# A change to a kernel

A Trainium2 kernel in raw Bass. Each change is traced through the code before it is run; then its result is given, and at the end why.

## The inputs

From the reference program:

~~~python
D_MODEL = 1024
BATCH = 1
SEQ = 256
DEPTH = 1
GRID_W = 64
CTX_LEN = 256
HEAD_DIM = 64
ATTN_HEADS = 8
ATTN_KV_HEADS = 2
GQA_GROUP = ATTN_HEADS // ATTN_KV_HEADS
RET_HEADS = 8
ATTN_WIDTH = ATTN_HEADS * HEAD_DIM
KV_WIDTH = ATTN_KV_HEADS * HEAD_DIM
RET_WIDTH = RET_HEADS * HEAD_DIM
MIX_WIDTH = ATTN_WIDTH + RET_WIDTH
IN_PROJ_WIDTH = ATTN_WIDTH + 2 * KV_WIDTH + 4 * RET_WIDTH
SPLITS = (ATTN_WIDTH, ATTN_WIDTH + KV_WIDTH, ATTN_WIDTH + 2 * KV_WIDTH,
          ATTN_WIDTH + 2 * KV_WIDTH + RET_WIDTH, ATTN_WIDTH + 2 * KV_WIDTH + 2 * RET_WIDTH,
          ATTN_WIDTH + 2 * KV_WIDTH + 3 * RET_WIDTH)
FFN_HIDDEN = -(-8 * D_MODEL // (3 * 256)) * 256
N_MOD = 6
QBLOCK = 128
RET_CHUNK = 128
ROPE_BASE = 10000.0
ATTN_SCALE = HEAD_DIM ** -0.5
EPS = 1e-6
D_MIX = D_MODEL
HGRN_W = D_MIX // 2
CONV_W = D_MIX - HGRN_W
HGRN_HEADS = 4
HGRN_DV = HGRN_W // HGRN_HEADS
HGRN_DK = 128
HGRN_F = HGRN_HEADS * HGRN_DK
CONV_GROUPS = 8
CONV_K = 3
CHUNK = 64
def setup_inputs(seed=0):
    out = dict(first_inputs(seed))
    for name, value in second_inputs(seed + 1).items():
        if name != "x":
            out[name + "_2"] = value
    return out
def setup_inputs(seed=0):
    import zlib
    import numpy as np
    out = dict(_drawn_inputs(seed))
    spreads = {}
    factors = {'g_post_mix': 2.733,
     'g_post_ffn': 2.841,
     'q_norm_g': 8.0,
     'k_norm_g': 8.0,
     'ffn1_norm_2': 5.902,
     'mix_norm_2': 2.919,
     'lb_param_2': 8.0,
     'hgrn_out_norm_2': 8.0,
     'xattn_norm_2': 8.0,
     'mem_norm_2': 8.0,
     'ffn2_norm_2': 24.046,
     'final_norm_2': 8.085}
    for name, (base, spread) in spreads.items():
        noise = np.random.default_rng([zlib.crc32(name.encode()), seed]).standard_normal(out[name].shape)
        drawn = base * np.exp(spread * noise) if base else spread * noise
        out[name] = __import__('jax').numpy.asarray(drawn.astype(out[name].dtype))
    for name, factor in factors.items():
        out[name] = (out[name] * factor).astype(out[name].dtype)
    return out
~~~

## The kernel

This version passes the check below. Parts that the changes do not touch are left out, as marked.

~~~python
from contextlib import ExitStack
import numpy as np
import concourse.bass as bass
from concourse import mybir
F32 = mybir.dt.float32
F32R = mybir.dt.float32r
I32 = mybir.dt.int32
ALU = mybir.AluOpType
ACT = mybir.ActivationFunctionType
AX = mybir.AxisListType
P = 128
T = 256
TB = T // P
D = 1024
KC = D // P
HD = 64
HEADS = 8
KV_HEADS = 2
GROUP = HEADS // KV_HEADS
PAIRS = HEADS // 2
# ... lines 21 to 29 left out
W_KV = 0
W_IN = W_KV + 8
W_OUT = W_IN + 11
W_UP = [W_OUT + 4, 0, 0]
# ... lines 34 to 36 left out
W_IN2 = W_DN[1] + UP
W_OUT2 = W_IN2 + 14
W_Q = W_OUT2 + 4
W_O = W_Q + 4
W_UP[2] = W_O + 4
W_DN[2] = W_UP[2] + 2 * UP
N_W = W_DN[2] + UP
N_MOD = 24
MOD_A = 8
STREAM = [("w", W_KV)]
for _v in range(W_KV + 1, W_IN):
    STREAM += [("w", _v), ("mod", _v - W_KV - 1)]
STREAM.append(("mod", MOD_A - 1))
IN_MODS = [0, 2, 2, 2, 2, 0, 0, 0, 0, 0, 0]
_m = MOD_A
for _j in range(11):
    STREAM.append(("w", W_IN + _j))
    for _ in range(IN_MODS[_j]):
        STREAM.append(("mod", _m))
        _m += 1
LATE_MODS = 4
STREAM += [("mod", m) for m in range(_m, N_MOD - LATE_MODS)]
STREAM += [("w", W_OUT), ("w", W_OUT + 1), ("mod", N_MOD - 4), ("mod", N_MOD - 3), ("w", W_OUT + 2),
           ("mod", N_MOD - 2), ("mod", N_MOD - 1)]
W_REG = W_OUT + RING
STREAM += [("w", v) for v in range(W_REG, N_W)]
HEAD_UNITS = W_REG + N_MOD
RAW_AT = {unit: u for u, unit in enumerate(STREAM)}
MODS_IN = (MOD_A + sum(IN_MODS)) // 2
# ... lines 66 to 72 stand in the diff
_at = 0
for _name, _n in [("g_pre_mix", 8), ("g_post_mix", 8), ("g_pre_ffn", 8), ("g_post_ffn", 8), ("b_mod", 48),
                  ("ffn1_norm", 8), ("mix_norm", 8), ("xattn_norm", 8), ("mem_norm", 8), ("ffn2_norm", 8),
                  ("conv_w", 12), ("cond", 16), ("decay_rows", 16), ("decay_pairs", 8), ("qk_gain", 128)]:
    COLS[_name] = (_at, _at + _n)
    _at += _n
N_COLS = _at
CONST1 = {}
_at = 0
for _name, _n in [("fwd_dist", 384), ("bwd_dist", 384), ("from_start", T), ("to_end", T), ("ctx_dist", 4),
                  ("rope_cos", TB * HD), ("rope_sin", TB * HD)]:
    CONST1[_name] = (_at, _at + _n)
    _at += _n
N_CONST1 = _at
def shape_constants():
    i = np.arange(P, dtype=np.float32)
    ident = np.eye(P, dtype=np.float32)
    fixed = np.concatenate([ident, np.ones((P, P), np.float32)], axis=1)
    diff = i[None, :] - i[:, None]
    zero = np.zeros((P, P), np.float32)
    fwd = np.concatenate([zero, np.maximum(diff, 0), P + diff], axis=1)
    bwd = np.concatenate([P - diff, np.maximum(-diff, 0), zero], axis=1)
    t = np.arange(T, dtype=np.float32)
    rows = lambda a: np.broadcast_to(a, (P, a.shape[-1]))
    ctx_dist = np.stack([T - 1 - i, T - 1 - (i + P), i, i + P], axis=1)
    inv = (10000.0 ** (-np.arange(HD // 4, dtype=np.float32) / (HD // 4))).astype(np.float32)
    row, col = np.floor(t / 64), t % 64
    ang = np.concatenate([row[:, None] * inv, col[:, None] * inv], axis=1).astype(np.float32)
    cos, sin = np.cos(ang), np.sin(ang)
# ... lines 102 to 116 left out
class BankPlan:
# ... lines 118 to 124 left out
    def signalled(self, name, bank):
        self.of[name] = (bank, self.fills[bank], self.signals[bank])
        self.fills[bank] += 1
        self.signals[bank] += 1
FIRST_T = [(stage, 2 * half + e) for half in range(2) for stage in ("xT", "ctxT") for e in range(2)]
def plan_banks():
    plan = BankPlan()
    def transposes(stage, n):
        for q in range(n):
            plan.signalled((stage, q), 5 + q % 2)
    def ffn(f):
# ... lines 136 to 138 left out
        for c in range(UP):
            plan.signalled(("gateT", f, c), 6)
        for tb in range(TB):
            for half in range(2):
                plan.streamed(("down", f, tb, half), tb * 2 + half)
    def four_transposes(stage):
        for q in range(4):
            plan.signalled((stage, q), 4 + q)
    four_transposes("memT")
    for c in range(4):
        for tb in range(TB):
            plan.streamed(("kv", c, tb), (c % 2) * 2 + tb)
    plan.streamed("mod_a", 7)
    transposes("keyT", 4)
    for n, name in enumerate(FIRST_T):
        plan.signalled(name, 4 + n % 4)
    for part, banks in [("kr", [0, 1, 2, 3]), ("vr", [4, 5, 6, 0]), ("kava", [1, 2, 3, 4]),
                        ("qa", [5, 6]), ("qr", [0, 1])]:
        for tile, bank in enumerate(banks):
            plan.streamed((part, tile), bank)
    plan.streamed("mod_b", 7)
    plan.signalled("states", 4)
    transposes("krT", 2)
    transposes("kaT", 1)
    transposes("qaT", 2)
    for s in range(2 * HEADS):
        plan.signalled(("scores", s), s % 2)
        if UNIT_STEPS.get(s) == 9:
            for tb in range(TB):
                plan.streamed(("gr", tb), 6 + tb)
        plan.signalled(("probsT", s), 2)
        for c, step in MOD_STEPS.items():
            if step == s:
                plan.signalled(("mod_col", c), 3)
    for q in range(2):
        plan.signalled(("qrT", q), 3)
    plan.streamed(("att", 0), 4)
    plan.streamed(("att", 1), 5)
    plan.streamed(("ret", 0), 6)
    plan.streamed(("ret", 1), 7)
    for r in range(HEADS):
        plan.signalled(("ret_scores", r), 4 + r % 2)
        if r == HEADS - 2:
            plan.signalled(("mod_col", N_MOD // 2 - 2), 3)
    plan.signalled(("mod_col", N_MOD // 2 - 1), 4)
    for c in range(2):
        for tb in range(TB):
            plan.streamed(("mix_out", tb, c), tb * 2 + c)
    for q in range(4):
        plan.signalled(("gain_row", q), 4 + q % 2)
    for q in range(2):
        plan.signalled(("mixT", q), 6 + q)
    four_transposes("ffn0T")
    ffn(0)
    four_transposes("ffn1T")
    ffn(1)
    four_transposes("mix2T")
    for part, banks in [("zf", [0, 1]), ("zq", [2, 3]), ("zi", [0, 1]), ("zc", [2, 3]), ("zu", [0, 1]),
                        ("zb", [2, 3]), ("zg", [0, 1])]:
        for tb, bank in enumerate(banks):
            plan.streamed((part, tb), bank)
    transposes("hqT", 2)
    transposes("hkT", 2)
    for blk in range(TB):
        plan.signalled(("diag", blk), 5 + blk)
    for level in range(LEVELS):
        for blk in range(TB):
            plan.signalled(("decay", level, blk), [4, 7][blk])
            plan.signalled(("pairs", level, blk), 5 + blk)
        for step, name in ((LEVELS - 2, "uT"), (LEVELS - 1, "bT")):
            if level == step:
                plan.signalled(f"{name}0", 6)
                plan.signalled(f"{name}1", 5)
    for blk in range(TB):
        plan.signalled(("decay", LEVELS, blk), [4, 7][blk])
    plan.signalled("cross", 5)
    for blk in range(TB):
        plan.signalled(("hgrn", blk), [4, 7][blk])
    plan.signalled(("mix2oT", 0), 6)
    plan.signalled(("mix2oT", 1), 5)
    for c in range(2):
        for tb in range(TB):
# ... lines 221 to 223 left out
        for tb in range(TB):
            plan.streamed(("mq", tb, c), tb * 2 + c)
    transposes("mqT", 4)
    for h in range(MEM_HEADS):
        for tb in range(TB):
            plan.signalled(("mscores", h, tb), [4, 7][tb])
        plan.signalled(("mprobsT", h), 5 + h % 2)
    for half in range(2):
        for tb in range(TB):
# ... lines 233 to 235 left out
        for tb in range(TB):
# ... lines 237 to 240 left out
def two_blocks_kernel(nc, io):
    plan = plan_banks()
# ... lines 243 to 245 left out
    def sem(name):
        if name not in named:
            named[name] = sems.enter_context(nc.semaphore(name))
        return named[name]
    with sems, stack:
# ... lines 251 to 256 left out
        hT_hi = sb("hT_hi", [P, KC, T], F32R)
        hT_lo = sb("hT_lo", [P, KC, T], F32R)
# ... lines 259 to 311 left out
        decay_arg, decay_mat = carve(at, 384), carve(at + 384, 384)
        decay_mats = [decay_mat]
        q_dec = carve(at + 768, 2, T); q_decayed = carve(at + 1280, 2, T); at += 2048
# ... lines 315 to 320 left out
        decay_mats.append(probs[:, 0, 0:384])
# ... lines 322 to 325 left out
        ctx_decay = sb("ctx_decay", [P, 4, HEADS])
        lg_rows = sb("lg_rows", [P, 16])
        lg_pairs = sb("lg_pairs", [P, 8])
# ... lines 329 to 334 left out
        def c1(name, a=0, b=None):
            lo, hi = CONST1[name]
            return const1[:, lo + a:(lo + b if b is not None else hi)]
# ... lines 338 to 360 left out
        bank = [stack.enter_context(nc.psum_tensor(f"bank{b}", [P, 512], F32)) for b in range(8)]
# ... lines 362 to 377 left out
        def read_out(eng, name):
            b, k, _ = plan.of[name]
            eng.wait_ge(bank_read[b], k + 1)
        def bank_of(name):
            return bank[plan.of[name][0]]
        def full_sem(name):
            return bank_full[plan.of[name][0]]
        def read_sem(name):
            return bank_read[plan.of[name][0]]
# ... lines 387 to 399 left out
        def product_done(eng, name, c):
# ... lines 401 to 403 left out
            last = {"mix_out": W_OUT + 2, "mix2_out": W_OUT2 + 2, "mem_out": W_O + 1}
# ... lines 405 to 442 left out
        def _(pool):
            def low_part(v_slot, u_slot, count):
                pool.wait_ge(hi_ready, count)
                pool.tensor_tensor(w_lo[:, v_slot, :], raw[:, u_slot, :], w_hi[:, v_slot, :].bitcast(F32),
                                   ALU.subtract).then_inc(split_ready, 1)
# ... lines 448 to 454 left out
        def _(act):
# ... lines 456 to 472 left out
            def split_behind(p):
# ... lines 474 to 476 left out
                while n < min(p + 1 + RING, W_IN + 8) and reach(n):
# ... lines 478 to 482 left out
            def norm_stats(src, ready):
# ... lines 484 to 491 left out
                act.activation(rms[:, :], ssq[:, :], ACT.Sqrt, scale=1.0 / D, bias=eps[:, 0:1]).then_inc(sem("norm_rms"), 1)
                act.wait_ge(sem("norm_rstd"), n + 1)
            xn_junk = [rows[:, 0, :]]
            def norm_scale(src, dst):
                act.activation(dst[:, 0, :], src[:, 0, :], ACT.Copy, scale=rstd[:, 0:1]).then_inc(sem("xn_a"), 1)
            def split_T(stage, gain=None, shifted=False, hi=hT_hi, n=4, qs=None, first=0):
                for q in qs or range(n):
                    if shifted:
                        act.wait_ge(sem("full_T"), shifts[0] + 1)
                        act.activation(hi[:, 2 * q:2 * q + 2, :], shift_buf(shifts[0]), ACT.Copy).then_inc(sem("T_hi"), 1)
# ... lines 502 to 504 left out
                    if gain is None:
                        act.activation(hi[:, first + 2 * q:first + 2 * q + 2, :].rearrange("p a t -> p (a t)"), b[:, :], ACT.Copy)\
                            .then_inc(sem("T_hi"), 1)
                    else:
                        act.activation(hi[:, 2 * q, :], b[:, 0:T], ACT.Copy, scale=gain[:, 2 * q:2 * q + 1])
                        act.activation(hi[:, 2 * q + 1, :], b[:, T:2 * T], ACT.Copy, scale=gain[:, 2 * q + 1:2 * q + 2])\
                            .then_inc(sem("T_hi"), 1)
            shifts = [0]
            def copy_out(name, dst, func=ACT.Copy, n=512, scale=1.0):
                act.activation(dst, bank_of(name)[:, 0:n], func, scale=scale).then_inc(read_sem(name), 1)
# ... lines 515 to 518 left out
            act.activation(lg_rows[:, :], col("decay_rows"), ACT.Exp).then_inc(sem("lg_exp"), 1)
            act.activation(lg_pairs[:, :], col("decay_pairs"), ACT.Exp).then_inc(sem("lg_exp"), 1)
# ... lines 521 to 526 left out
            for c in range(4):
# ... lines 528 to 531 left out
                for tb in range(TB):
                    dst = (mem_k if c < 2 else memV)[:, tb, (c % 2) * 512:(c % 2 + 1) * 512]
                    copy_out(("kv", c, tb), dst, scale=rstd_mem[:, tb:tb + 1])
# ... lines 535 to 537 left out
                if c == 2:
                    act.wait_ge(sem("lg_neg"), 2)
                    act.wait_ge(sem("const1_loaded"), 16)
                    for fb in range(2):
                        for jb in range(TB):
                            a = act.activation(ctx_decay[:, 2 * fb + jb, :], lg_rows[:, 8 * fb:8 * fb + 8], ACT.Exp,
                                               scale=c1("ctx_dist", 2 * fb + jb, 2 * fb + jb + 1))
                            a.then_inc(sem("ctx_decay"), 1)
            split_to(W_IN + 1)
            for q in range(4):
                b = filled(act, ("keyT", q))
                act.activation(memKT[:, 2 * q:2 * q + 2, :].rearrange("p a t -> p (a t)"), b[:, :], ACT.Copy)\
                    .then_inc(read_sem(("keyT", q)), 1)
            for n in range(4):
                if n == 2:
                    split_to(W_IN + 2)
                split_T(None, shifted=True, hi=[hT_hi, hcT_hi][n % 2], qs=[2 * (n // 2), 2 * (n // 2) + 1])
            for part, v, n in [("kr", 0, 2), ("vr", 2, 2), ("kava", 4, 1), ("qa", 5, 2), ("qr", 7, 2)]:
                split_to(W_IN + {"kr": 4, "vr": 5, "kava": 6, "qa": 8, "qr": 9}[part])
                used(W_IN + v + n - 1)
# ... lines 558 to 563 left out
                elif part == "kava":
# ... lines 565 to 567 left out
                    act.activation(head_rms[:, 0:8], head_ss[:, 0:8], ACT.Sqrt, scale=1.0 / HD, bias=eps[:, 0:1])\
# ... lines 569 to 572 left out
                else:
                    act.wait_ge(sem("kr_done"), 1)
                    for tb in range(TB):
                        copy_out((part, tb), staged[:, tb, :])
                    act.wait_ge(sem("qa_ss"), 1)
                    act.activation(head_rms[:, :], head_ss[:, :], ACT.Sqrt, scale=1.0 / HD, bias=eps[:, 0:1])\
                        .then_inc(sem("qa_rms"), 1)
            for q in range(2):
                b = filled(act, ("krT", q))
                for e in range(2):
                    half = slice(64 * e, 64 * e + 64)
                    ins = act.activation(krT.rearrange("p (n e) t -> p n e t", e=2)[half, 2 * q:2 * q + 2, e, :],
                                         b[half, :].rearrange("p (n t) -> p n t", t=T), ACT.Copy)
                ins.then_inc(read_sem(("krT", q)), 1)
            b = filled(act, ("kaT", 0))
            for e in range(2):
                half = slice(64 * e, 64 * e + 64)
                ins = act.activation(kaT[half, e, :], b[half, :], ACT.Copy)
            ins.then_inc(read_sem(("kaT", 0)), 1)
            def queries_out(name, dst, qs=(0, 1)):
                for q in qs:
                    b = filled(act, (name, q))
                    act.activation(dst[:, 2 * q:2 * q + 2, :].rearrange("p a t -> p (a t)"), b[:, :], ACT.Copy)\
                        .then_inc(read_sem((name, q)), 1)
            queries_out("qaT", qaT)
            split_to(W_IN + 10)
            def attention_probs(s):
                act.wait_ge(sem("neg_max"), s + 1)
                if s >= 2:
# ... lines 602 to 607 stand in the diff
                b = filled(act, ("probsT", s))
                if s >= 2:
                    act.wait_ge(sem("att_step"), s - 1)
                act.activation(probsT[:, s % 2, :], b[:, :], ACT.Copy).then_inc(read_sem(("probsT", s)), 1)
                if s + 2 < 2 * HEADS:
                    attention_probs(s + 2)
                if s in SPLIT_STEPS:
                    split_to(SPLIT_STEPS[s] + 1)
                if s == GR_STEP:
                    act.wait_ge(sem("rope_done"), 6)
                    used(W_IN + 10)
                    for tb in range(TB):
# ... lines 620 to 637 stand in the diff
            act.wait_ge(sem("att_step"), 2 * HEADS)
            for tb in range(TB):
                act.activation(hT_hi[:, 0:4, tb * P:(tb + 1) * P], bank_of(("att", tb))[:, :].rearrange("p (a t) -> p a t", t=P),
                               ACT.Copy).then_inc(sem("T_hi"), 1)
            for r in range(2, HEADS):
                decays(r)
                if r % 2 == 0:
                    query_decays(r)
                if r in (3, 5):
                    split_to(W_OUT + (r + 1) // 2)
            act.activation(silu_gr[:].rearrange("p a n -> p (a n)"), silu_gr[:].rearrange("p a n -> p (a n)"), ACT.Silu)\
                .then_inc(sem("silu_gr"), 1)
            for tb in range(TB):
                act.wait_ge(sem("ret_centred"), tb + 1)
                act.activation(probs[:, tb, :], xn[:, tb, 512:1024], ACT.Square).then_inc(sem("ret_sq"), 1)
            act.wait_ge(sem("ret_var"), 1)
            act.activation(head_rms[:, :], head_ss[:, :], ACT.Sqrt, scale=1.0 / HD, bias=eps[:, 0:1])\
                .then_inc(sem("ret_rms"), 1)
            split_to(W_OUT + 4)
            split_T("mixT", n=2, first=4)
            for q in range(4):
                b = filled(act, ("gain_row", q))
                act.activation(rows[:, q // 2, (q % 2) * 512:(q % 2 + 1) * 512], b[:, :], ACT.Copy)\
                    .then_inc(read_sem(("gain_row", q)), 1)
            def post_norm(y, name):
                for c in range(2):
                    product_done(act, name, c)
                    copy_out((*name, 0, c), y[:, 0, c * 512:(c + 1) * 512])
# ... lines 666 to 670 left out
            split_to(W_OUT + 4 + RING)
            def ffn(f):
                up, dn = W_UP[f], W_DN[f]
                def silu_gate(c, before):
                    act.wait_ge(split_used, before)
                    for tb in range(TB):
                        act.activation(gate[:, c % 3, tb, :], bank[(c % 3) * 2 + tb][:, 0:256], ACT.Silu,
                                       scale=rstd[:, tb:tb + 1] if f else 1.0)\
                            .then_inc(sem("gate_silu"), 1)
                g0 = plan.of[("gateT", f, 0)][2]
                def gate_hi(c, full, at):
                    act.wait_ge(bank_full[6], full)
                    act.activation(gT_hi[:, at, :] if isinstance(at, slice) else gT_hi[:, bass.ds(at, 2), :],
                                   bank[6][:, :].rearrange("p (a t) -> p a t", t=T), ACT.Copy).then_inc(sem("gateT_hi"), 1)
                split_to(up + RING)
                for c in range(2):
                    split_to(up + 2 * c + 5)
                    silu_gate(c, up + 2 * c + 2)
                    if c:
                        gate_hi(0, g0 + 1, slice(0, 2))
# ... lines 691 to 704 left out
                gate_hi(UP - 1, g0 + UP, slice(2 * UP - 2, 2 * UP))
# ... lines 706 to 731 left out
            act.activation(lb_p[:].rearrange("p a n -> p (a n)"), lb_p[:].rearrange("p a n -> p (a n)"), ACT.Exp)\
                .then_inc(sem("lb_exp"), 1)
            def streamed_out(k, part, dst, func=ACT.Copy):
                split_to(W_IN2 + 2 * k + 2 + RING)
                used(W_IN2 + 2 * k + 1)
                for tb in range(TB):
                    copy_out((part, tb), dst[:, tb, :], func, scale=rstd[:, tb:tb + 1])
            def level_decays(level):
                for blk in range(TB):
# ... lines 741 to 743 left out
                    act.activation(qk_dec[level % 2][:, blk * 512:(blk + 1) * 512], b[:, :], ACT.Exp)\
                        .then_inc(read_sem(("decay", level, blk)), 1)
# ... lines 746 to 754 left out
            for q in range(2):
                b = filled(act, ("hqT", q))
                act.activation(hqT[:, q * 512:(q + 1) * 512], b[:, :], ACT.Copy, scale=P ** -0.5)\
                    .then_inc(read_sem(("hqT", q)), 1)
            for q in range(2):
                b = filled(act, ("hkT", q))
                act.activation(hkT[:, q * 512:(q + 1) * 512], b[:, :], ACT.Copy).then_inc(read_sem(("hkT", q)), 1)
            for step in range(8):
# ... lines 763 to 771 left out
                if step == LEVELS - 1:
                    for j in range(2):
                        b = filled(act, f"uT{j}")
                        act.activation(uT.rearrange("p (c t) -> p c t", t=T + 2)[:, 2 * j:2 * j + 2, 2:T + 2],
                                       b[:, :].rearrange("p (c t) -> p c t", t=T), ACT.Copy).then_inc(read_sem(f"uT{j}"), 1)
            streamed_out(6, "zg", silu_zg, ACT.Silu)
            for j in range(2):
                read_out(act, f"bT{j}")
                act.activation(hT_hi[:, 4 + 2 * j:6 + 2 * j, :], conv[:, 2 * j:2 * j + 2, :], ACT.Copy)\
# ... lines 781 to 787 left out
            act.activation(head_rms[:, 0:8], head_ss[:, 0:8], ACT.Sqrt, scale=1.0 / P, bias=eps[:, 0:1])\
# ... lines 789 to 792 left out
            for c in range(2):
                used(W_Q + 2 * c + 1)
                for tb in range(TB):
                    copy_out(("mq", tb, c), mq[:, tb, c * 512:(c + 1) * 512], scale=rstd[:, tb:tb + 1])
                for q in (2 * c, 2 * c + 1):
                    b = filled(act, ("mqT", q))
                    act.activation(mqT[:, 2 * q:2 * q + 2, :].rearrange("p a t -> p (a t)"), b[:, :], ACT.Copy)\
                        .then_inc(read_sem(("mqT", q)), 1)
            for h in range(MEM_HEADS):
                for tb in range(TB):
# ... lines 803 to 806 left out
                    act.activation(mprobs[:, tb, :], bank_of(("mscores", h, tb))[:, 0:T], ACT.Exp, scale=MEM_HD ** -0.5,
                                   bias=row_max[:, s:s + 1], accum_out=row_sum[:, s:s + 1])\
                        .then_inc(read_sem(("mscores", h, tb)), 1)
# ... lines 810 to 812 left out
                act.activation(mprobsT[:, h % 2, :], b[:, :], ACT.Copy).then_inc(read_sem(("mprobsT", h)), 1)
# ... lines 814 to 820 left out
        def _(dve):
# ... lines 822 to 828 left out
            def norm_stats(src, ready):
# ... lines 830 to 832 left out
                dve.tensor_tensor_reduce(out=junk[0], in0=src[:, 1, :], in1=src[:, 1, :], scale=1.0, scalar=0.0,
# ... lines 834 to 839 left out
            hi_seen = [0]
            shifts = [0]
            shifted_names = []
            def shifted_T_parts(parts):
# ... lines 844 to 856 left out
                def low(n, name, shift, hi, lo):
                    hi_seen[0] += 1
                    dve.wait_ge(sem("T_hi"), hi_seen[0])
                    k = slice(2 * name[1], 2 * name[1] + 2)
                    dve.tensor_tensor(lo[:, k, :], shift_buf(n), hi[:, k, :].bitcast(F32), ALU.subtract)\
                        .then_inc(read_sem(name), 1)
# ... lines 863 to 868 left out
            def split_T(stage, gain=None, shift=None, hi=hT_hi, lo=hT_lo, n=4, first=0):
# ... lines 870 to 872 left out
                for q in range(n):
                    name = (stage, q)
                    hi_seen[0] += 1
                    dve.wait_ge(sem("T_hi"), hi_seen[0])
                    b = bank_of(name)
                    if gain is None:
                        k = slice(first + 2 * q, first + 2 * q + 2)
                        dve.tensor_tensor(lo[:, k, :], b[:, :].rearrange("p (a t) -> p a t", t=T),
                                          hi[:, k, :].bitcast(F32), ALU.subtract).then_inc(read_sem(name), 1)
                    else:
                        for e in range(2):
                            k = 2 * q + e
                            ins = dve.scalar_tensor_tensor(out=lo[:, k, :], in0=b[:, e * T:(e + 1) * T],
                                                           scalar=gain[:, k:k + 1], in1=hi[:, k, :].bitcast(F32),
                                                           op0=ALU.mult, op1=ALU.subtract)
                        ins.then_inc(read_sem(name), 1)
# ... lines 889 to 911 left out
            dve.tensor_scalar(lg_pairs[:, :], lg_pairs[:, :], -1.0, None, ALU.mult).then_inc(sem("lg_neg"), 1)
            def weigh_mod(m):
                u, c, half = RAW_AT[("mod", m)], m // 2, m % 2
                dve.wait_ge(raw_ready[u % RING], 16 * (u // RING + 1))
                if half == 0 and (2 <= c < MOD_A // 2 or c >= MOD_A // 2 + 2):
                    if c - 2 >= MODS_IN:
                        filled(dve, ("mod_col", c - 2))
                    else:
                        dve.wait_ge(sem("mod_col"), c - 1)
# ... lines 921 to 945 left out
            for n, base in ((0, 0), (1, HD)):
                g = col("qk_gain", base, base + HD)
                cs, sn = (tables[:, 2 * n + e, :].rearrange("p (b d) -> p b d", d=HD) for e in range(2))
                cos_t = c1("rope_cos").rearrange("p (b d) -> p b d", d=HD)
                sin_t = c1("rope_sin").rearrange("p (b d) -> p b d", d=HD)
# ... lines 951 to 955 left out
            dve.wait_ge(sem("mod_col"), MOD_A // 2)
            b = bank_of("mod_a")
# ... lines 958 to 960 left out
            dve.tensor_tensor(a_mix[:], a_mix[:], heads_bc(col("g_pre_mix"), 8, 2), ALU.mult).then_inc(read_sem("mod_a"), 1)
            read_out(dve, "mod_a")
            sides = {"xT": ((a_mix[:, :, 0], mod[:, 0:8, 0]), hT_hi, hT_lo), "ctxT": ((a_mix[:, :, 1], mod[:, 0:8, 1]), hcT_hi, hcT_lo)}
# ... lines 964 to 972 left out
            for e in range(2):
                other = slice(64 * (1 - e), 64 * (1 - e) + 64)
# ... lines 975 to 977 left out
            for tb in range(TB):
                rope(staged[:, tb, :], c1("rope_cos", tb * HD, (tb + 1) * HD), c1("rope_sin", tb * HD, (tb + 1) * HD),
                     heads(krn[:, tb, :]), HEADS)
            read_out(dve, ("kr", 3))
            for fb in range(2):
                for jb in range(TB):
                    ins = dve.tensor_tensor(heads(k_fb[:, fb, jb, :]), heads(staged[:, 2 + jb, :]),
                                            heads_bc(ctx_decay[:, 2 * fb + jb, :], HEADS, HD), ALU.mult)
# ... lines 986 to 1002 left out
            for e in range(2):
                other = slice(64 * (1 - e), 64 * (1 - e) + 64)
# ... lines 1005 to 1015 left out
            for tb in range(TB):
                ins = dve.tensor_tensor(heads(staged[:, tb, :]), heads(staged[:, tb, :]),
                                        heads_bc(head_rstd[:, tb * 8:tb * 8 + 8], HEADS, HD), ALU.mult)
            chain(ins)
            for tb in range(TB):
                rope(staged[:, tb, :], tables[:, 0, tb * HD:(tb + 1) * HD], tables[:, 1, tb * HD:(tb + 1) * HD],
                     qan[:, tb, :].rearrange("p (j k d) -> p k j d", k=KV_HEADS, d=HD), HEADS)
            b = filled(dve, "states")
            for e in range(2):
                half = slice(64 * e, 64 * e + 64)
                ins = dve.tensor_copy(state.rearrange("p a (n e) c -> p a n e c", e=2)[half, :, :, e, :],
                                      b[half, :].rearrange("p (a n c) -> p a n c", a=2, c=HD))
            ins.then_inc(read_sem("states"), 1)
            def decay_of(r):
                if r:
                    dve.wait_ge(sem("decay_mat"), r)
                chain(dve.tensor_scalar(decay_arg, c1("fwd_dist"), lg_rows[:, r:r + 1], None, ALU.mult))
                dve.scalar_tensor_tensor(out=decay_arg, in0=c1("bwd_dist"), scalar=lg_rows[:, 8 + r:9 + r], in1=decay_arg,
                                         op0=ALU.mult, op1=ALU.add).then_inc(sem("decay_arg"), 1)
            def negative_max(s, name, n, scale):
                b = filled(dve, name)
                chain(dve.reduce_max(row_max[:, s:s + 1], b[:, 0:n], AX.X))
                dve.tensor_scalar(row_max[:, s:s + 1], row_max[:, s:s + 1], -scale, None, ALU.mult).then_inc(sem("neg_max"), 1)
            def normalise(s):
                read_out(dve, ("scores", s))
                chain(dve.reciprocal(row_inv[:, s:s + 1], row_sum[:, s:s + 1]))
                dve.tensor_scalar(probs[:, s % 2, :], probs[:, s % 2, :], row_inv[:, s:s + 1], None, ALU.mult)\
                    .then_inc(sem("probs_ready"), 1)
            def mod_column(cs, name):
                b = bank_of(name)
                ins = dve.tensor_tensor(mod[:, 4 * cs[0]:4 * cs[-1] + 4, 0], b[:, 0:4 * len(cs)],
                                        col("b_mod", 4 * cs[0], 4 * cs[-1] + 4), ALU.add)
                ins.then_inc(read_sem(name), 1)
                read_out(dve, name)
            dve.wait_ge(sem("mod_col"), MODS_IN)
            mod_column(list(range(MOD_A // 2, MODS_IN)), "mod_b")
            def retention_queries():
                read_out(dve, ("qr", 1))
                filled(dve, ("krT", 1))
                for tb in range(TB):
                    rope(staged[:, 2 + tb, :], c1("rope_cos", tb * HD, (tb + 1) * HD), c1("rope_sin", tb * HD, (tb + 1) * HD),
                         heads(qrn[:, tb, :]), HEADS, (krn[:, 0, :], krn[:, 1, :]))
            for s in range(2):
                negative_max(s, ("scores", s), 512, HD ** -0.5)
            for s in range(2 * HEADS):
                normalise(s)
                if s + 2 < 2 * HEADS:
                    negative_max(s + 2, ("scores", s + 2), 512, HD ** -0.5)
                if s in WEIGH_STEPS:
                    weigh_mod(WEIGH_STEPS[s])
                for c, step in MOD_STEPS.items():
                    if step == s:
                        filled(dve, ("mod_col", c))
# ... lines 1069 to 1082 stand in the diff
                    read_out(dve, ("qrT", 1))
                    if r:
                        dve.wait_ge(sem("ret_step"), r)
                    for fb in range(2):
                        dve.tensor_tensor(q_decayed[:, fb, :], qrT[:, r // 2, :], q_dec[:, fb, :], ALU.mult)\
                            .then_inc(sem("q_decayed"), 1)
                dve.wait_ge(sem("decay_mat"), r + 1)
                m = decay_mats[r % 2]
                chain(dve.tensor_tensor(m[:, P:2 * P], m[:, P:2 * P], ident, ALU.add))
                b = filled(dve, ("ret_scores", r))
                if r >= 2:
                    dve.wait_ge(sem("ret_step"), r - 1)
                for jb in range(TB):
                    ins = dve.scalar_tensor_tensor(out=ret_p[:, r % 2, jb * T:(jb + 1) * T], in0=b[:, jb * T:(jb + 1) * T],
                                                   scalar=HD ** -0.5, in1=m[:, (1 - jb) * P:(3 - jb) * P],
                                                   op0=ALU.mult, op1=ALU.mult)
                ins.then_inc(read_sem(("ret_scores", r)), 1)
                if r + 2 < HEADS:
# ... lines 1101 to 1106 stand in the diff
            late_column(N_MOD // 2 - 2)
            dve.wait_ge(sem("ret_step"), HEADS)
            for tb in range(TB):
                b = bank_of(("ret", tb))
                chain(dve.reduce_sum(row_max[:, tb * 8:tb * 8 + 8], heads(b[:, :]), AX.X))
                chain(dve.tensor_scalar(row_max[:, tb * 8:tb * 8 + 8], row_max[:, tb * 8:tb * 8 + 8], -1.0 / HD, None, ALU.mult))
                ins = dve.tensor_tensor(heads(xn[:, tb, 512:1024]), heads(b[:, :]),
                                        heads_bc(row_max[:, tb * 8:tb * 8 + 8], HEADS, HD), ALU.add)
                ins.then_inc(sem("ret_centred"), 1)
            for tb in range(TB):
                dve.wait_ge(sem("ret_sq"), tb + 1)
                ins = dve.reduce_sum(head_ss[:, tb * 8:tb * 8 + 8], heads(probs[:, tb, :]), AX.X)
            ins.then_inc(sem("ret_var"), 1)
            dve.wait_ge(sem("ret_rms"), 1)
            chain(dve.reciprocal(head_rstd[:, :], head_rms[:, :]))
            for tb in range(TB):
                v = xn[:, tb, 512:1024]
                chain(dve.tensor_tensor(heads(v), heads(v), heads_bc(head_rstd[:, tb * 8:tb * 8 + 8], HEADS, HD), ALU.mult))
                dve.wait_ge(sem("silu_gr"), 1)
                dve.tensor_tensor(v, v, silu_gr[:, tb, :], ALU.mult).then_inc(read_sem(("ret", tb)), 1)
            split_T("mixT", n=2, first=4)
            late_column(N_MOD // 2 - 1)
            dve.tensor_tensor(gain_col[:, 0, :], mod[:, 16:24, 0], col("g_post_mix"), ALU.mult)
            chain(dve.tensor_tensor(gain_col[:, 1, :], mod[:, 40:48, 0], col("g_post_ffn"), ALU.mult))
            for g in range(2):
                dve.tensor_tensor(gain_diag[g].rearrange("p (k t) -> p k t", t=P), over_heads(ident, KC, P),
                                  heads_bc(gain_col[:, g, :], KC, P), ALU.mult).then_inc(sem("gain_diag"), 1)
            chain(dve.tensor_scalar(a_ffn[:, :], mod[:, 32:40, 0], 1.0, None, ALU.add))
            chain(dve.tensor_tensor(a_ffn[:, :], a_ffn[:, :], col("g_pre_ffn"), ALU.mult))
            def post_norm(y, name, g):
                for c in range(2):
                    product_done(dve, name, c)
                    dve.tensor_copy(y[:, 1, c * 512:(c + 1) * 512], bank_of((*name, 1, c))[:, :])\
                        .then_inc(read_sem((*name, 1, c)), 1)
# ... lines 1141 to 1143 left out
                for c in range(2):
                    d = slice(c * 512, (c + 1) * 512)
# ... lines 1146 to 1156 left out
            def add_to_x(name, scale=None):
                for c in range(2):
                    product_done(dve, name, c)
                    for tb in range(TB):
                        key = (*name, tb, c)
                        xs = x[:, tb, c * 512:(c + 1) * 512]
                        dve.scalar_tensor_tensor(out=xs, in0=bank_of(key)[:, :], scalar=1.0 if scale is None else scale,
                                                 in1=xs, op0=ALU.mult, op1=ALU.add).then_inc(read_sem(key), 1)
            def ffn(f):
# ... lines 1166 to 1173 left out
                def gate_lo(his, at):
                    dve.wait_ge(sem("gateT_hi"), his)
                    s = at if isinstance(at, slice) else bass.ds(at, 2)
                    dve.tensor_tensor(gT_lo[:, s, :], bank[6][:, :].rearrange("p (a t) -> p a t", t=T),
                                      gT_hi[:, s, :].bitcast(F32), ALU.subtract).then_inc(bank_read[6], 1)
                gated(0, silu0)
                gated(1, silu0 + 2)
                gate_lo(UP * f + 1, slice(0, 2))
# ... lines 1182 to 1186 left out
                gate_lo(UP * (f + 1), slice(2 * UP - 2, 2 * UP))
# ... lines 1188 to 1199 left out
            dve.tensor_tensor(lb_p[:], lb_p[:], over_heads(lb, 2, 512), ALU.subtract).then_inc(sem("lb_diff"), 1)
# ... lines 1201 to 1211 left out
            dve.tensor_tensor(logf_lo[:], fgate[:], logf_hi[:].bitcast(F32), ALU.subtract).then_inc(sem("logf_lo"), 1)
            mask = lambda n: over_heads(level_mask[:, n, :], 4, P).bitcast(I32)
            sc = lambda blk: scT[:, blk * 512:(blk + 1) * 512].rearrange("p (h t) -> p h t", t=P)
            def keep_pairs(level, name):
                for blk in range(TB):
                    b = filled(dve, (*name, blk))
                    dve.copy_predicated(sc(blk), mask(level + 1), b[:, :].rearrange("p (h t) -> p h t", t=P))\
                        .then_inc(read_sem((*name, blk)), 1)
# ... lines 1220 to 1248 left out
            def gated_convolution():
                for j in range(2):
                    b = filled(dve, f"bT{j}")
                    dve.tensor_tensor(conv[:, 2 * j:2 * j + 2, :], conv[:, 2 * j:2 * j + 2, :],
                                      b[:, :].rearrange("p (c t) -> p c t", t=T), ALU.mult).then_inc(read_sem(f"bT{j}"), 1)
            for level in range(LEVELS + 1):
# ... lines 1255 to 1263 left out
                if level == 4:
                    dve.wait_ge(split_used, W_IN2 + 10)
                    read_out(dve, ("zc", 1))
                    for tb in range(TB):
                        dve.scalar_tensor_tensor(out=zc_sb[:, tb, :], in0=bank_of(("zu", tb))[:, :], scalar=rstd[:, tb:tb + 1],
                                                 in1=zc_sb[:, tb, :], op0=ALU.mult, op1=ALU.mult).then_inc(read_sem(("zu", tb)), 1)
            b = filled(dve, "cross")
            dve.tensor_copy(crossT, b[:, :]).then_inc(read_sem("cross"), 1)
            for j in range(2):
                dve.wait_ge(sem("conv_hi"), j + 1)
                dve.tensor_tensor(hT_lo[:, 4 + 2 * j:6 + 2 * j, :], conv[:, 2 * j:2 * j + 2, :],
                                  hT_hi[:, 4 + 2 * j:6 + 2 * j, :].bitcast(F32), ALU.subtract).then_inc(sem("conv_lo"), 1)
# ... lines 1276 to 1284 left out
            for blk in range(TB):
                b = bank_of(("hgrn", blk))
                v = xn[:, blk, 0:512]
                dve.tensor_tensor(v.rearrange("p (h d) -> p h d", d=P), b[:, :].rearrange("p (h d) -> p h d", d=P),
                                  heads_bc(head_rstd[:, 4 * blk:4 * blk + 4], 4, P), ALU.mult)\
                    .then_inc(read_sem(("hgrn", blk)), 1)
# ... lines 1291 to 1302 left out
            for h2 in range(2):
                dve.wait_ge(sem("matt_step"), 2 * h2 + 2)
                for tb in range(TB):
                    b = bank_of(("matt", h2, tb))
                    dve.tensor_tensor(xn[:, tb, h2 * 512:(h2 + 1) * 512].rearrange("p (h d) -> p h d", d=MEM_HD),
                                      b[:, :].rearrange("p (h d) -> p h d", d=MEM_HD),
                                      heads_bc(inv[:, 2 * h2:2 * h2 + 2, tb], 2, MEM_HD), ALU.mult)\
                        .then_inc(read_sem(("matt", h2, tb)), 1)
# ... lines 1311 to 1321 left out
        def _(pe):
# ... lines 1323 to 1326 left out
            def unit(v, ready, tiles, ks, n, first, last, slot=None):
                pe.wait_ge(split_ready, ready)
                s = v % RING
                for hi, lo, tb, out in tiles:
                    for e, k in enumerate(ks):
                        t = slice(tb * P, (tb + 1) * P)
                        w = slice(e * n, (e + 1) * n)
# ... lines 1334 to 1336 left out
            def project(v, names, tiles=None, halves=(0, 1), ready=None):
                tiles = tiles or [(hT_hi, hT_lo, 0), (hT_hi, hT_lo, 1)]
# ... lines 1339 to 1368 left out
            def mod_columns(name, c, accs, col0=0):
                b = bank_of(name)
# ... lines 1371 to 1375 left out
            def mod_columns_a(c):
                pe.wait_ge(mod_used, 2 * c + 2)
                mod_columns("mod_a", c, [acc_a[:, c % 2, cond, :] for cond in range(2)], 8 * c).then_inc(sem("mod_col"), 1)
            def mod_columns_b(c):
                pe.wait_ge(mod_used, 2 * c + 2)
                if c >= MODS_IN:
                    free(pe, ("mod_col", c))
                    mod_columns(("mod_col", c), c, [acc_b[:, c % 2, :]]).then_inc(full_sem(("mod_col", c)), 1)
                else:
                    mod_columns("mod_b", c, [acc_b[:, c % 2, :]], 4 * (c - 4)).then_inc(sem("mod_col"), 1)
# ... lines 1386 to 1408 left out
            both = [(hT_hi, hT_lo, 0), (hT_hi, hT_lo, 1), (hcT_hi, hcT_lo, 0), (hcT_hi, hcT_lo, 1)]
            chunk = [MOD_A // 2]
            j = 0
            for part, units, tiles in [("kr", 2, both), ("vr", 2, both), ("kava", 1, both), ("qa", 2, both[:2]), ("qr", 2, both[:2])]:
                for e in range(units):
# ... lines 1414 to 1425 left out
                    unit(W_IN + j, W_IN + j + 1, [(*t, o) for t, o in zip(tiles, outs)], ks, n, e == 0, e == units - 1)
# ... lines 1427 to 1432 left out
            for fb in range(2):
                for h in range(HEADS):
# ... lines 1435 to 1456 left out
            def weighted(s):
# ... lines 1458 to 1461 left out
                b = free(pe, ("att", tb))
# ... lines 1463 to 1466 left out
            def retained(r):
                read_out(pe, ("ret_scores", r))
                pe.wait_ge(sem("q_decayed"), 2 * (r // 2) + 2)
                read_out(pe, "states")
                for ib in range(TB):
# ... lines 1472 to 1475 left out
                    for fb in range(2):
                        ins = pe.matmul(o, q_decayed[:, fb, ib * P:(ib + 1) * P], state[:, fb, r, :],
                                        start=False, stop=(fb == 1))
                ins.then_inc(sem("ret_step"), 1)
            def input_unit(j):
                part, e = "gr", (j - 9) % 2
                outs = [(free(pe, (part, tb)) if e == 0 else bank_of((part, tb))) for tb in range(TB)]
                unit(W_IN + j, W_IN + j + 1, [(hT_hi, hT_lo, tb, outs[tb]) for tb in range(TB)], range(4 * e, 4 * e + 4), 512,
# ... lines 1484 to 1486 left out
            for s in range(2 * HEADS):
                if s + 2 < 2 * HEADS:
# ... lines 1489 to 1501 left out
                if 2 * HEADS - 3 <= s < 2 * HEADS - 1:
                    pe.wait_ge(sem("rope_done"), 8)
                    transposes("qrT", qrn, qs=[s - (2 * HEADS - 3)])
            weighted(2 * HEADS - 1)
            def retention_scores(r):
                b = free(pe, ("ret_scores", r))
# ... lines 1508 to 1510 left out
                ins.then_inc(full_sem(("ret_scores", r)), 1)
            def mix_out(half, c):
                v = W_OUT + 2 * half + c
                outs = [(free(pe, ("mix_out", tb, c)) if half == 0 else bank_of(("mix_out", tb, c))) for tb in range(TB)]
                unit(v, v + 1, [(hT_hi, hT_lo, tb, outs[tb]) for tb in range(TB)], range(4 * half, 4 * half + 4), 512,
# ... lines 1516 to 1519 left out
            for r in range(HEADS):
                if r + 1 < HEADS:
# ... lines 1522 to 1525 left out
                if r == HEADS - 2:
                    mod_columns_b(N_MOD // 2 - 2)
            mix_out(0, 1)
            mod_columns_b(N_MOD // 2 - 1)
# ... lines 1530 to 1548 left out
            def ffn(f, stage):
                up, dn = W_UP[f], W_DN[f]
                def up_chunk(c, ready, frees, inputs=None):
                    for half in range(2):
# ... lines 1553 to 1557 left out
                        unit(up + 2 * c + half, ready + half + 1,
                             [(hT_hi, hT_lo, tb, bank[(c % 3) * 2 + tb]) for tb in range(TB)],
# ... lines 1560 to 1579 left out
                def down(k):
# ... lines 1581 to 1586 left out
                    for n, (tb, e, half) in enumerate(order):
                        t = slice(tb * P, (tb + 1) * P)
                        o = free(pe, ("down", f, tb, half)) if k == 0 and e == 0 else bank_of(("down", f, tb, half))
                        w = slice(e * D + half * 512, e * D + half * 512 + 512)
# ... lines 1591 to 1655 left out
            for blk in range(TB):
                b = free(pe, ("diag", blk))
                for h in range(HG_HEADS):
                    s = slice(blk * 512 + h * P, blk * 512 + (h + 1) * P)
# ... lines 1660 to 1662 left out
            for step in range(8):
# ... lines 1664 to 1667 left out
                unit(v, v + 1, [(hT_hi, hT_lo, tb, outs[tb]) for tb in range(TB)], range(4 * half, 4 * half + 4), 512,
# ... lines 1669 to 1682 left out
            for blk in range(TB):
                b = free(pe, ("hgrn", blk))
                for h in range(HG_HEADS):
                    d = slice(h * P, (h + 1) * P)
# ... lines 1687 to 1692 left out
            def mix2_out(half, c):
                v = W_OUT2 + 2 * (1 - half) + c
                outs = [(free(pe, ("mix2_out", tb, c)) if half == 1 else bank_of(("mix2_out", tb, c))) for tb in range(TB)]
                unit(v, v + 1, [(hT_hi, hT_lo, tb, outs[tb]) for tb in range(TB)], range(4 * half, 4 * half + 4), 512,
# ... lines 1697 to 1770 left out
    cut = lambda w, at: w[:, at:at + 512]
# ... lines 1772 to 1822 left out
~~~

## The check

Each version is built for the chip and then run in the instruction-level simulator with its race detector on. The run must end, and the outputs must be finite and agree with the reference within bounds. A version can fail by a data race, a semaphore race, a deadlock, NaN or inf, wrong values, a read of memory that it has not written, or a refusal by the build. The simulator fills memory that was never written with NaN and refuses most reads of bytes that still belong to an earlier tile.

## Change 1, to the kernel above

~~~diff
--- before.py
+++ after.py
@@ -66,7 +66,7 @@
 MOD_STEPS = {MODS_IN: 6, MODS_IN + 1: 12}
 WEIGH_STEPS = {2: 2 * MODS_IN, 4: 2 * MODS_IN + 1, 8: 2 * MODS_IN + 2, 10: 2 * MODS_IN + 3}
 UNIT_STEPS = {5: 9, 11: 10}
-SPLIT_STEPS = {0: W_IN + 10, 15: W_OUT}
+SPLIT_STEPS = {0: W_IN + 10, 13: W_OUT}
 QR_STEP, GR_STEP = 6, 13
 WEIGH_HEADS = {2: N_MOD - 4, 3: N_MOD - 3, 5: N_MOD - 2, 6: N_MOD - 1}
 COLS = {}
@@ -602,6 +602,17 @@
                     filled(act, ("probsT", s - 2))
                 act.activation(probs[:, s % 2, :], bank_of(("scores", s))[:, :], ACT.Exp, scale=HD ** -0.5,
                                bias=row_max[:, s:s + 1], accum_out=row_sum[:, s:s + 1]).then_inc(read_sem(("scores", s)), 1)
+            def decays(r):
+                act.wait_ge(sem("decay_arg"), r + 1)
+                if r >= 2:
+                    read_out(act, ("ret_scores", r - 2))
+                act.activation(decay_mats[r % 2], decay_arg, ACT.Exp).then_inc(sem("decay_mat"), 1)
+            def query_decays(r):
+                if r:
+                    act.wait_ge(sem("q_decayed"), r)
+                act.activation(q_dec[:, 0, :], c1("from_start"), ACT.Exp, scale=lg_pairs[:, r // 2:r // 2 + 1])
+                act.activation(q_dec[:, 1, :], c1("to_end"), ACT.Exp, scale=lg_pairs[:, 4 + r // 2:5 + r // 2])\
+                    .then_inc(sem("q_dec"), 1)
             attention_probs(0)
             attention_probs(1)
             for s in range(2 * HEADS):
@@ -620,18 +631,8 @@
                         copy_out(("gr", tb), silu_gr[:, tb, :])
                 if s >= 2 * HEADS - 2:
                     queries_out("qrT", qrT, [s - (2 * HEADS - 2)])
-            def decays(r):
-                act.wait_ge(sem("decay_arg"), r + 1)
-                if r >= 2:
-                    read_out(act, ("ret_scores", r - 2))
-                act.activation(decay_mats[r % 2], decay_arg, ACT.Exp).then_inc(sem("decay_mat"), 1)
-            def query_decays(r):
-                if r:
-                    act.wait_ge(sem("q_decayed"), r)
-                act.activation(q_dec[:, 0, :], c1("from_start"), ACT.Exp, scale=lg_pairs[:, r // 2:r // 2 + 1])
-                act.activation(q_dec[:, 1, :], c1("to_end"), ACT.Exp, scale=lg_pairs[:, 4 + r // 2:5 + r // 2])\
-                    .then_inc(sem("q_dec"), 1)
-            decays(0)
+                if s == 2 * HEADS - 2:
+                    decays(0)
             query_decays(0)
             filled(act, ("probsT", 2 * HEADS - 1))
             decays(1)
@@ -1069,14 +1070,8 @@
                         mod_column([c], ("mod_col", c))
                 if s == QR_STEP:
                     retention_queries()
-                if s >= 2 * HEADS - 2:
-                    decay_of(s - (2 * HEADS - 2))
-            for tb in range(TB):
-                hi_seen[0] += 1
-                dve.wait_ge(sem("T_hi"), hi_seen[0])
-                t = slice(tb * P, (tb + 1) * P)
-                dve.tensor_tensor(hT_lo[:, 0:4, t], bank_of(("att", tb))[:, :].rearrange("p (a t) -> p a t", t=P),
-                                  hT_hi[:, 0:4, t].bitcast(F32), ALU.subtract).then_inc(read_sem(("att", tb)), 1)
+                if s in (2 * HEADS - 3, 2 * HEADS - 1):
+                    decay_of((s - (2 * HEADS - 3)) // 2)
             for r in range(HEADS):
                 if r % 2 == 0:
                     dve.wait_ge(sem("q_dec"), r // 2 + 1)
@@ -1101,6 +1096,13 @@
                     decay_of(r + 2)
                 if r in WEIGH_HEADS:
                     weigh_mod(WEIGH_HEADS[r])
+                if r == 1:
+                    for tb in range(TB):
+                        hi_seen[0] += 1
+                        dve.wait_ge(sem("T_hi"), hi_seen[0])
+                        t = slice(tb * P, (tb + 1) * P)
+                        dve.tensor_tensor(hT_lo[:, 0:4, t], bank_of(("att", tb))[:, :].rearrange("p (a t) -> p a t", t=P),
+                                          hT_hi[:, 0:4, t].bitcast(F32), ALU.subtract).then_inc(read_sem(("att", tb)), 1)
             def late_column(c):
                 filled(dve, ("mod_col", c))
                 mod_column([c], ("mod_col", c))
~~~

### Trace

1. The diff, hunk by hunk.
   - `SPLIT_STEPS`: the split of unit W_OUT on ACT moves from step 15 to step 13 (raw ring slot, `w_hi` slot, `hi_ready`).
   - ACT definitions: `decays` and `query_decays` move above the attention loop, text unchanged.
   - ACT loop: `decays(0)` moves from after the loop to the end of step 14 (`decay_arg`, `decay_mat`, semaphores `decay_arg` and `decay_mat`).
   - DVE attention loop: `decay_of(0)` moves from step 14 to step 13; `decay_of(1)` stays at step 15.
   - DVE: the two subtractions that form `hT_lo[:, 0:4, t]` from the ("att", tb) banks leave their place before the retention loop. They touch `T_hi`, `hi_seen` and `read_sem(("att", tb))`.
   - DVE retention loop: the same subtractions reappear at the end of trip r = 1.

2. Split of W_OUT at step 13. Does its raw data arrive in time? `MOD_A` is 8 and `IN_MODS` sums to 8, so `_m` is 16 and MODS_IN is 8. After ("w", W_IN+10) the stream carries mods 16 to 19, then W_OUT, W_OUT+1, mods 20 and 21, W_OUT+2, mods 22 and 23, then W_REG = W_OUT + RING. For every W unit to appear once, RING must be 3. The raw slot of W_OUT therefore last held the unit three places earlier, mod 17. `WEIGH_STEPS` has 4: 17, so DVE consumes it at step 4, well before ACT step 13. The `w_hi` slot W_OUT % 3 last held W_IN+8, a "qr" unit, consumed before attention begins. The split stands ahead of `used(W_IN + 10)` and needs nothing from W_IN+10's slot. The later targets at r = 3 and r = 5, W_OUT+2 and W_OUT+3, still rise in order. The body of `split_to` is left out; on the printed counts this closes.

3. `decay_of(0)` at DVE step 13. With r = 0 the `if r:` wait is skipped. It reads `lg_rows` and `const1`, both ready long before, and writes `decay_arg`, then increments `decay_arg` to 1. ACT takes it at the end of step 14 with `act.wait_ge(sem("decay_arg"), r + 1)`, that is 1. DVE step 13 needs `read_out(dve, ("scores", 13))` and, for `negative_max(15, ...)`, scores 15. ACT issues exp 13 in its step 11, and nothing in that path needs `decays(0)`. No cycle here.

4. `decay_of(1)` at DVE step 15 waits for `decay_mat` to reach 1, which `decays(0)` gives at ACT step 14. Does ACT step 14 need anything from DVE step 15? It needs probsT 14, which follows normalise(14), then qrT 0, which PE transposes in its s = 13 trip, then `decay_arg` 1. None comes from DVE step 15. The single `decay_arg` buffer is overwritten only after that wait, so the exp of `decays(0)` has finished reading it. Closed by `dve.wait_ge(sem("decay_mat"), r)`.

5. Does `decay_mat` or `decay_arg` alias storage still in use at the earlier time? Both are carved at lines 312 to 313. The carves before them and the other users of that arena are left out, so it stays open and is not counted. `decays(1)`, which writes `probs[:, 0, 0:384]`, remains behind `filled(act, ("probsT", 2 * HEADS - 1))` and is not moved.

6. `T_hi` counts for the moved subtractions. ACT increments `T_hi` twice in its `att` copies, after `att_step` reaches 16. The next printed `T_hi` increments belong to `split_T("mixT", n=2, first=4)`, and DVE's matching `split_T` comes after the retention loop. `hi_seen` is therefore raised in the same order as before, and the counts agree.

7. `read_sem(("att", tb))` in the moved block. The plan has `plan.streamed(("att", 0), 4)` and `plan.streamed(("att", 1), 5)`. The next fills of these banks come from `plan.signalled(("ret_scores", r), 4 + r % 2)`: ret_scores 0 takes bank 4 and ret_scores 1 takes bank 5. The fills between, ret 0 and ret 1, take banks 6 and 7. Who releases the att fill? ACT's copy of the att bank increments only `T_hi`. The DVE subtraction carries `.then_inc(read_sem(("att", tb)), 1)`, which is `bank_read[4]` for tb = 0 and `bank_read[5]` for tb = 1. It is the only printed increment for those fills.

8. Who waits on that release? PE's `retention_scores(r)` opens with `b = free(pe, ("ret_scores", r))`. The body of `free` is left out. Its companion `read_out` waits for `bank_read[b]` to reach k + 1, where k counts the fills before the named one, and `signalled` counts one fill per name. A bank is free for fill k once the k earlier fills have been read. Calling att 0 fill a of bank 4, ret_scores 0 is fill a + 1, and PE needs `bank_read[4]` at a + 1. That value is reached only by the DVE subtraction for tb = 0.

9. DVE's order after the change, by hand. Step 15 ends with `decay_of(1)`. Trip r = 0: wait for `q_dec` 1, given by ACT's `query_decays(0)`; then `read_out(dve, ("qrT", 1))`, given by ACT step 15; both `q_decayed` products; wait for `decay_mat` 1; add the identity. Then `b = filled(dve, ("ret_scores", r))` with r = 0 waits for `bank_full[4]` from `retention_scores(0)`. The att subtractions stand under `if r == 1:`, at the end of the following trip. DVE therefore waits for ret_scores 0 before it can issue the read that lets PE write ret_scores 0.

10. Can another path break the cycle? Could ACT supply the missing `bank_read[4]`? After the loop ACT runs `query_decays(0)`, `decays(1)` and the att copies, which give `T_hi` alone. At r = 2, `decays(2)` waits for `decay_arg` 3, which comes from DVE's `decay_of(2)` behind the blocked wait. PE's next printed bank 4 user, `("mod_col", N_MOD // 2 - 1)`, comes after the retention loop. Could DVE overtake its own wait? The Trainium skill describes VectorE's queue as strict FIFO, so the later subtraction cannot run past the wait in front of it. Bank 5 repeats the pattern: trip r = 1 waits for ret_scores 1, which needs the att 1 read at the end of that same trip.

11. Might a left-out line of `free` hold no wait at all? Then `retention_scores(0)` would overwrite bank 4 while ACT and DVE still needed the att sums, and the same name guards reuse of other banks in the printed PE code. That would be a fault of another kind rather than a pass. The printed use of `free` beside per-bank read counts makes the wait the natural reading.

12. Weighing. The split and the decay moves close on their counts; aliasing of the carves is unseen. The moved att subtractions close a loop on every schedule: DVE at r = 0 waits for bank 4 to be filled with ret_scores 0, PE waits for bank 4's att sums to be read, and that read sits later on DVE. ACT then stops in `decays(2)`. The forecast is a deadlock at the start of the retention loop.

Verdict before the run: it deadlocks (chance of passing: 3 in 100).

### Result

The version deadlocked.

~~~text
DeadlockException: Deadlock detected!
simulate(): machine quiescent with 28 timeline(s) still parked — deadlock:
  core 0 I-142: parked on SemWait { wait: SyncWait { sync_type: semaphore, id: 121, ant_name: Some("split_ready"), wait_mode: sem_ge_imm, wait_value: Some(21), wait_reg: None }, receive_overhead_ns: 0 }
  core 0 I-1984: parked on SemWait { wait: SyncWait { sync_type: semaphore, id: 104, ant_name: Some("bank4_full"), wait_mode: sem_ge_imm, wait_value: Some(5), wait_reg: None }, receive_overhead_ns: 7 }
  core 0 I-240: parked on SemWait { wait: SyncWait { sync_type: semaphore, id: 120, ant_name: Some("hi_ready"), wait_mode: sem_ge_imm, wait_value: Some(21), wait_reg: None }, receive_overhead_ns: 35 }
  core 0 I-3937: parked on SemWait { wait: SyncWait { sync_type: semaphore, id: 112, ant_name: Some("bank4_read"), wait_mode: sem_ge_imm, wait_value: Some(7), wait_reg: None }, receive_overhead_ns: 29 }
[cut]
~~~

## Trying a fix

Steps 7 to 9 found this fault. Counting the plan, ("att", 0) is fill 6 of bank 4 and ret_scores 0 is fill 7 with signal 4, so `bank4_read` 7 is PE's wait and `bank4_full` 5 is DVE's. The two 21s belong to W_OUT + 1, held up behind.

~~~diff
--- before.py
+++ after.py
@@ -1085,4 +1085,11 @@
                 m = decay_mats[r % 2]
                 chain(dve.tensor_tensor(m[:, P:2 * P], m[:, P:2 * P], ident, ALU.add))
+                if r == 0:
+                    for tb in range(TB):
+                        hi_seen[0] += 1
+                        dve.wait_ge(sem("T_hi"), hi_seen[0])
+                        t = slice(tb * P, (tb + 1) * P)
+                        dve.tensor_tensor(hT_lo[:, 0:4, t], bank_of(("att", tb))[:, :].rearrange("p (a t) -> p a t", t=P),
+                                          hT_hi[:, 0:4, t].bitcast(F32), ALU.subtract).then_inc(read_sem(("att", tb)), 1)
                 b = filled(dve, ("ret_scores", r))
                 if r >= 2:
@@ -1097,11 +1104,4 @@
                 if r in WEIGH_HEADS:
                     weigh_mod(WEIGH_HEADS[r])
-                if r == 1:
-                    for tb in range(TB):
-                        hi_seen[0] += 1
-                        dve.wait_ge(sem("T_hi"), hi_seen[0])
-                        t = slice(tb * P, (tb + 1) * P)
-                        dve.tensor_tensor(hT_lo[:, 0:4, t], bank_of(("att", tb))[:, :].rearrange("p (a t) -> p a t", t=P),
-                                          hT_hi[:, 0:4, t].bitcast(F32), ALU.subtract).then_inc(read_sem(("att", tb)), 1)
             def late_column(c):
                 filled(dve, ("mod_col", c))
~~~

Both att reads now precede DVE's first wait for ret_scores, and the `T_hi` increments they need come from ACT after `decays(1)`, which depends on nothing later on DVE. Banks 4 and 5 are thus released, while the subtractions still follow the first query products. The new risk is that `q_decayed` is written before `T_hi` proves `weighted(15)` finished, should its carve alias an attention operand. That, and the earlier decay writes, leave a modest doubt. Chance of passing: 88 in 100.

The patched version passed the check.

The run confirms that releasing both att banks ahead of DVE's first wait for retention scores ends the deadlock. The patched version was not run on a chip. The patch cures the fault and keeps the early decays and split. It gives up deferring the subtractions past the score products of trips 0 and 1. Their old place, before the loop, would also serve. The passed run reported no race over `q_decayed`. Its carve is printed, at `at + 1280`, but the base `at` and the other users of that storage are not.

## Why change 1 failed

The rule is that a read which releases a bank must not stand behind its own engine's wait for that bank's next fill, or for work that needs that fill. The plan's `4 + r % 2` makes ret_scores 0 and 1 the next fills of the two att banks. Before the change, the `hT_lo` subtractions stood ahead of the retention loop and protected it.

A chip would hang too: the waits are in the program, and the Trainium skill calls VectorE's queue strict FIFO and lists unsatisfiable waits among the causes of hangs. Not run there.

The trace in hindsight. Steps 7 to 10 decided it. One detail of step 10 is false: after ret_scores 0 the plan's next fill of bank 4 is ret_scores 2, not `("mod_col", N_MOD // 2 - 1)`. The forecast does not rest on it, since neither releases the att fill. Step 2's RING of 3 recounts: W_KV to W_OUT+2 are each listed once before the final run, so that run must start at W_OUT+3. Step 8 rested on the left-out body of `free`; the parked `bank4_read` wait settles that it does wait, and with it step 11's doubt. Step 2 also leaned on the unseen `split_to`, and step 5 left the carve aliasing open. The patched version keeps the early `decays(0)` and the split at 13, so those doubts end there as far as the simulator goes.

To carry over. When a read that releases a PSUM bank is moved later on an engine, look up the bank's next fill in the plan and check that the engine does not wait for that fill, or for work that needs it, before the moved read.
